# A change to a kernel

A Trainium2 kernel in raw Bass. Each change is traced through the code before it is run; then its result is given, and at the end why.

## The inputs

From the reference program:

~~~python
D_MODEL = 1024
BATCH = 1
SEQ = 256
DEPTH = 2
M_HEADS = 4
M_HEAD_DIM = 256
M_WIDTH = M_HEADS * M_HEAD_DIM
M_CHUNK = 128
CONV_WIDTH = 5
ATT_SLOTS = 8
ATT_HEAD_DIM = 64
ATT_PATTERNS = ((128, 1), (512, 4), (2048, 16))
N_PATTERNS = 3
ATT_HEADS = ATT_SLOTS * N_PATTERNS
ATT_WIDTH = ATT_HEADS * ATT_HEAD_DIM
ATT_OUT = ATT_SLOTS * ATT_HEAD_DIM
D_FF = -(-8 * D_MODEL // (3 * 256)) * 256
DN_ALPHA = (2 * DEPTH) ** 0.25
DN_BETA = (8 * DEPTH) ** -0.25
LN_EPS = 1e-5
NEG = -1e30
IN_SECTIONS = (2 * M_WIDTH, M_WIDTH, M_WIDTH, 4 * M_HEADS, 3 * ATT_WIDTH, 2 * D_MODEL)
N_IN = sum(IN_SECTIONS)
CTX_LEN = 256
GRID_W = 64
N_MIXERS = 4
MLP_HIDDEN = 4 * D_MODEL
N_MOD = 6
NORM_EPS = 1e-6
NEG_INF = -1e30
ATTN_HEADS = 16
ATTN_KV_HEADS = 4
ATTN_GROUP = ATTN_HEADS // ATTN_KV_HEADS
HEAD_DIM = D_MODEL // ATTN_HEADS
WINDOW = 128
ATTN_BLOCK = 128
ROPE_BASE = 10000.0
ROPE_AXIS_DIM = HEAD_DIM // 2
ROPE_FREQS = ROPE_AXIS_DIM // 2
GLA_HEADS = 4
GLA_VAL_DIM = D_MODEL
def setup_inputs(seed=0):
    out = dict(first_inputs(seed))
    for name, value in second_inputs(seed + 1).items():
        if name != "x":
            out[name + "_2"] = value
    return out
def setup_inputs(seed=0):
    import zlib
    import numpy as np
    out = dict(_drawn_inputs(seed))
    spreads = {}
    factors = {'conv_w': 5.326,
     'conv_b': 58.199,
     'gn_w': 8.0,
     'b_ada': 5.21,
     'g_pre_mix_2': 4.575,
     'g_post_mix_2': 6.206,
     'g_pre_mlp_2': 6.005,
     'g_post_mlp_2': 6.824,
     'attn_sink_2': 8.0,
     'gla_gate_bias_2': 3.632,
     'gla_g_norm_2': 40.021}
    for name, (base, spread) in spreads.items():
        noise = np.random.default_rng([zlib.crc32(name.encode()), seed]).standard_normal(out[name].shape)
        drawn = base * np.exp(spread * noise) if base else spread * noise
        out[name] = jnp.asarray(drawn.astype(out[name].dtype))
    for name, factor in factors.items():
        out[name] = (out[name] * factor).astype(out[name].dtype)
    return out
~~~

## The kernel

This version passes the check below. Parts that the changes do not touch are left out, as marked.

~~~python
import concourse.bass as bass
import concourse.mybir as mybir
import numpy as np
from contextlib import ExitStack
F32 = mybir.dt.float32
ALU = mybir.AluOpType
ACT = mybir.ActivationFunctionType
AX = mybir.AxisListType
P = 128
D = 1024
KD = D // P
T = 256
NT = T // P
DEPTH = 2
# ... lines 15 to 26 left out
D_FF = 2816
FFT = D_FF // P
# ... lines 29 to 35 left out
RING = 7
ORDER = (1, 2, 4, 5, 7, 6, 3)
FIRST_ORDER = (1, 2, 5, 7, 6, 3, 4)
LAST_ORDER = (1, 2, 4, 7, 6, 5, 3)
KH = KD // 2
HP = 256
CK = D + 4
ADA_SLOTS = 2
ADA_LATER = [8 + i for i in range(16)]
ADA_EARLY = (4, 8)
# ... lines 46 to 48 left out
ADA_TAIL = list(range(20, 24))
ADA_NEXT = list(range(8))
# ... lines 51 to 106 left out
NC2 = P + 2 * T + NT * 2 * T
# ... lines 108 to 131 left out
    at, out = 0, {}
# ... lines 133 to 138 left out
M, ARENA = memory([("RING", RING * KH * PW), ("ADAW", ADA_SLOTS * 2 * CK), ("CROW", 3 * CK),
# ... lines 140 to 150 left out
class Progress:
    phase = ""
    def __init__(self, engine, marks):
        self.engine, self.marks, self.count, self.phase_now = engine, marks, 0, ""
    def step(self, name=None):
        self.count += 1
        if name is not None:
            self.marks[Progress.phase, self.engine, name] = self.count
        return 1
    def drained(self, key):
        if key is None:
            return self.step()
        self.marks[Progress.phase, "drainer", key] = self.engine
        return self.step(key + " drained")
    def at(self, name):
        return self.marks.get((Progress.phase, self.engine, name), 1)
    def start(self, phase):
        self.over()
        Progress.phase, self.count, self.phase_now = phase, 0, phase
# ... lines 170 to 174 left out
def program(nc, a, out, marks):
    with ExitStack() as ctx:
        def sem(name):
            return ctx.enter_context(nc.semaphore(name))
# ... lines 179 to 181 left out
        rows1_in, rows2_in = sem("rows1_in"), sem("rows2_in")
        panel_in = [sem(f"panel{i}_in") for i in range(RING)]
# ... lines 184 to 191 left out
        params_in, prev_in, ranks_in = sem("params_in"), sem("prev_in"), sem("ranks_in")
        small_in, par2_in = sem("small_in"), sem("par2_in")
        PE, AC, DV = (Progress(n, marks) for n in ("pe", "act", "dve"))
        def area(start, *shape):
            n = int(np.prod(shape))
            v = arena[:, start:start + n]
            if len(shape) == 1:
                return v
            names = "abcd"[:len(shape)]
            return v.rearrange(f"p ({' '.join(names)}) -> p {' '.join(names)}", **dict(zip(names, shape)))
# ... lines 202 to 225 left out
        UT = area(M["UT"], KD, T)
        QK = area(M["QK"], 16, T)
        SIG = area(M["SIG"], KD, T)
        AQ = area(M["AQ"], 12, T)
        AK = area(M["AK"], 12, T)
        GT = area(M["AQ"], FFT, T)
        VM = area(M["VM"], NT, M_WIDTH)
        rows = area(M["VM"], 2, D)
        VA = area(M["VA"], NT, A_WIDTH)
        ctx_early = area(M["VA"], NT, D)
# ... lines 236 to 248 left out
        W = M["WORK"]
# ... lines 250 to 255 left out
        sg = area(W, 4, 2 * T)
# ... lines 257 to 305 left out
        g1 = G0 + 11264
# ... lines 307 to 318 left out
        def start_panel(q):
            n = START_ORDER.index(q)
            if n == 0:
                return area(M["CROW"] + CK, 2, CK)
            return area(M["QK"] + (n - 1) * 2 * CK if n < 6 else M["VA"] + (n - 6) * 2 * CK, 2, CK)
        def slot(n, k, cols):
            if cols == WIDE:
                return ring[:, n % RING, :, :].rearrange("p a b -> p (a b)").unsqueeze(1)
            return ring[:, n % RING, :k, :cols]
# ... lines 328 to 331 left out
            engine.wait_ge(act_of[stage], AC.of(stage, "end"))
            engine.wait_ge(dve_of[stage], DV.of(stage, "end"))
        def combos(stage, nh):
# ... lines 335 to 341 stand in the diff
        down_k = [half_of(min(KD, FFT - KD * kg)) for kg in range(3)]
# ... lines 343 to 348 stand in the diff
        def down_combos(kg):
            sums = {i: area(at, down_k[kg], P) for i, at in down_at.items()}
            if kg < 2:
# ... lines 352 to 359 left out
        def tile(key):
            return banks[marks.get((Progress.phase, "bank", key), 0)]
        block = ctx.enter_context(nc.Block())
        @block.tensor
        def _(pe):
            st = {"next": 0, "tenant": {}, "held": set(), "panel": 0, "free": 0}
            def open_tile(key, b=None):
                if b is None:
                    b = st["next"]
                    while b in st["held"]:
                        b = (b + 1) % 8
                    st["next"] = (b + 1) % 8
                if b in st["tenant"]:
                    drained(*st["tenant"][b])
                st["tenant"][b] = key, Progress.phase
                marks[Progress.phase, "bank", key] = b
                return banks[b]
            def mm(out, lhsT, rhs, start=True, stop=True, done=None, t=False):
                if t:
                    ins = nc.tensor.transpose(out, lhsT, rhs)
                else:
                    ins = nc.tensor.matmul(out, lhsT, rhs, start=start, stop=stop)
                if done:
                    ins.then_inc(pe_done, PE.step(done + " full"))
                elif st["free"]:
                    ins.then_inc(panels_free, st["free"])
                    st["free"] = 0
            def panel(k=KD):
                w = []
                for h in range(0, k, half_of(k)):
                    n = st["panel"]
                    st["panel"] += 1
                    pe.wait_ge(panel_in[n % RING], 16 * (n // RING + 1))
                    w += [ring[:, n % RING, i, :] for i in range(half_of(k))]
                return w
            def wide():
                n = st["panel"]
                st["panel"] += 1
                pe.wait_ge(panel_in[n % RING], 16 * (n // RING + 1))
                return ring[:, n % RING, :, :].rearrange("p a b -> p (a b)")
            def release(w):
                st["free"] += -(-len(w) // KH)
            def drained(key, stage=None):
                stage = stage or Progress.phase
                who = marks.get((stage, "drainer", key))
                if who == "act":
                    pe.wait_ge(act_of[stage], AC.of(stage, key + " drained"))
                if who == "dve":
                    pe.wait_ge(dve_of[stage], DV.of(stage, key + " drained"))
            def feature_tiles(key, w, n, x, k=KD, cols=0):
                ps = open_tile(key)
                for j in range(2):
                    for i in range(k):
                        mm(ps[:, j * T:j * T + T], w[i][:, cols + (2 * n + j) * P:cols + (2 * n + j + 1) * P], x[:, i, :],
                           start=(i == 0), stop=(i == k - 1), done=key if j == 1 and i == k - 1 else None)
# ... lines 415 to 433 left out
            def half_tiles(keys, ws, n, tt, tiles):
                for key, w in zip(keys, ws):
                    if tt == 0:
                        tiles[key] = open_tile(key)
                    ps = tiles[key]
                    for j in range(2):
                        for i in range(KD):
                            if i % 4 == 0 and j == 0:
                                drained(f"U {tt} {i // 4}")
                            mm(ps[:, j * T + tt * P:j * T + tt * P + P], w[i][:, (2 * n + j) * P:(2 * n + j + 1) * P],
                               UT[:, i, tt * P:tt * P + P], start=(i == 0), stop=(i == KD - 1),
                               done=key if tt and j == 1 and i == KD - 1 else None)
# ... lines 446 to 487 left out
            for l in range(DEPTH):
# ... lines 489 to 495 left out
                tiles, wides = {}, {}
# ... lines 497 to 578 left out
                def scores(u):
# ... lines 580 to 582 left out
                    for tt in range(NT):
                        keys = [f"SC {2 * u + e} {tt}" for e in range(2)]
                        tiles = [open_tile(k) for k in keys]
# ... lines 586 to 649 left out
                for p in range(2):
                    for name in ("GA", "GB", "WA", "WB")[2 * (p == 0):]:
# ... lines 652 to 657 left out
                        for n in range(2):
                            x, k = {"WA": (SIG, KD), "WB": (OAT, A_OUT // P)}.get(name, (UT, KD))
                            feature_tiles(f"{name} {2 * p + n}", w, n, x, k)
                        release(w)
                pe.wait_ge(dve_done, DV.at("mix 3"))
                for p in range(2):
                    w = panel()
                    for tt in range(NT):
                        token_tile(f"WO {p} {tt}", w, tt, MIX)
# ... lines 667 to 689 stand in the diff
                    for kg, kh in enumerate(down_k):
                        w = panel(2 * kh)
                        if (p, kg) == (1, 2):
                            for tt in range(NT):
                                key = f"W2 1 {tt}"
                                ps = open_tile(key)
                                for i in range(2 * kh):
                                    mm(ps[:, :], GT[:, KD * kg + i, tt * P:tt * P + P], w[i], start=(i == 0),
                                       stop=(i == 2 * kh - 1), done=key if i == 2 * kh - 1 else None)
                            release(w)
                            continue
                        q = quarters(first_of[l, "w2"] + 2 * (3 * p + kg), kh)
                        x, sums = down_tokens(kg), down_combos(kg)
                        ops = {1: (q[0], x[0]), 2: (q[1], x[2]), 4: (q[3], sums[4]), 5: (down_sum[:, :kh], sums[5]),
                               7: (q[2], sums[7]), 6: (q[0], sums[6]), 3: (q[1], x[3])}
                        if kg == 2:
                            pe.wait_ge(dve_done, DV.at("W3 10 drained"))
# ... lines 707 to 732 left out
            def normed_transposes(tag, dg, tiles, over, stage=None):
                for tt in tiles:
                    pe.wait_ge(dve_of[stage or Progress.phase], DV.of(stage or Progress.phase, f"dg {tag} {tt}"))
# ... lines 736 to 751 left out
            def mlp(tag, tiles_, extra):
# ... lines 753 to 769 left out
                for p in range(2):
                    keys = [f"{tag} out {p} {tt}" for tt in range(tiles_)]
                    tiles = [open_tile(k) for k in keys]
# ... lines 773 to 782 left out
            def operands(q, x, T1, T2, T4):
                b11, b12, b21, b22 = x
# ... lines 785 to 790 left out
            def fast_mlp(tag, l, nh, extra, seam):
                tcomb = combos(tag, nh)
                hid = area(G0, MT, 2 * nh)
                x = [UT2[:, 4 * j:4 * j + 4, nh * n:nh * n + nh] for j in range(2) for n in range(2)]
                for p in range(MLP // PW):
                    w = panel()
                    ops = operands(quarters(first_of[l, "w_mlp_in"] + 2 * p), x, *tcomb)
# ... lines 798 to 809 left out
                for p in range(2):
                    tiles = {}
                    for kg in range(MT // KD):
                        w = panel()
                        x = [hid[:, KD * kg + 4 * j:KD * kg + 4 * j + 4, nh * n:nh * n + nh] for j in range(2) for n in range(2)]
                        ops = operands(quarters(first_of[l, "w_mlp_out"] + 8 * p + 2 * kg), x, *tcomb)
# ... lines 816 to 892 left out
            def scores(t):
                pe.wait_ge(dve_done, DV.at(f"rope {t}"))
                for tt in range(2):
                    keys = [f"SL {t} {e} {tt}" for e in range(2)]
                    tiles = [open_tile(k) for k in keys]
# ... lines 898 to 901 left out
                tiles = [open_tile(k) for k in keys]
# ... lines 903 to 1119 left out
        def _(act):
            def func(out, x, f, **kw):
                return nc.scalar.activation(out, x, f, **kw)
            def drain(key, out, f=ACT.Copy):
                return nc.scalar.activation(out, tile(key)[:, :out.free_size()], f)
# ... lines 1125 to 1180 left out
            def layer_params(l):
                act.dma_start(area(par, NPAR), a["params"][l]).then_inc(params_in, 16)
                if l:
                    act.dma_start(rows[:, :, :].rearrange("p a b -> p (a b)"),
                                  a["ln_prev"][l].partition_broadcast(P)).then_inc(prev_in, 16)
            layer_params(0)
            for l in range(DEPTH):
# ... lines 1188 to 1248 left out
                def va(n):
                    act.wait_ge(pe_done, PE.at(f"VA {n} full"))
                    drain(f"VA {n}", VA[:, n % 2, PW * (n // 2):PW * (n // 2) + PW]).then_inc(
# ... lines 1252 to 1259 left out
                def turned(u):
                    for n in (2 * u, 2 * u + 1):
                        if u:
                            act.wait_ge(pe_done, PE.at(f"AV {u - 1} full"))
                        for b in range(2):
                            act.wait_ge(pe_done, PE.at(f"PT {n} {b} full"))
                            drain(f"PT {n} {b}", PT[n % 2][:, 2 * b:2 * b + 2, :].rearrange("p a b -> p (a b)")).then_inc(
                                act_done, AC.drained(f"PT {n} {b}"))
                def values(u):
                    act.wait_ge(pe_done, PE.at(f"AV {u} full"))
                    ps = tile(f"AV {u}")
                    func(by_residue(OAT[:, u, :]), in_classes(ps[:, :T]), ACT.Copy).then_inc(
                        act_done, AC.drained(f"AV {u}"))
                def opened(b, n):
                    name = ("GA", "GB")[b]
                    act.wait_ge(pe_done, PE.at(f"{name} {n} full"))
                    drain(f"{name} {n}", sg[:, 2 * (n % 2) + b, :], ACT.Sigmoid).then_inc(
# ... lines 1277 to 1286 left out
                act.dma_start(rows[:, :, :].rearrange("p a b -> p (a b)"),
                              a["ln_mid"][l].partition_broadcast(P)).then_inc(rows2_in, 16)
# ... lines 1289 to 1304 left out
                        opened(b, n)
                root_of("ln1", 0)
                act.wait_ge(dve_done, DV.at("cols U"))
                tile_modulated("U", 0, (0, 1))
                root_of("ln1", 1)
                tile_modulated("U", 1, (0,))
                act.wait_ge(dve_done, DV.at("h U"))
                layer_params(l + 1)
                act.wait_ge(dve_done, DV.at("ln1 1"))
# ... lines 1314 to 1324 stand in the diff
                    func(down_block(p, 1, 2), tile(f"W2 {p} A")[:, :2 * P].rearrange("p (a b) -> p a b", a=2),
                        ACT.Copy).then_inc(act_done, AC.step(f"W2 {p} copied"))
                if l == DEPTH - 1:
                    act.wait_ge(dve_done, DV.at("W3 10 drained"))
                    act.wait_ge(params_in, 16 + 32 * DEPTH)
# ... lines 1330 to 1332 left out
                if l == DEPTH - 1:
# ... lines 1334 to 1634 left out
        def _(dve):
            V = nc.vector
            st = {"ada": 0}
            def tt_(out, x, y, op):
                return V.tensor_tensor(out, x, y, op)
# ... lines 1640 to 1643 left out
            def ada(q, n, conds, cols=(0, 1)):
# ... lines 1645 to 1680 left out
            def affine(tag):
                dve.wait_ge(pe_done, PE.at(f"{tag} 1 1 full"))
                for tt in range(NT):
                    tt_(H[:, tt, :], H[:, tt, :], rows[:, 0, :], ALU.mult).then_inc(dve_done, DV.step())
                dve.wait_ge(dve_done, DV.count)
                for tt in range(NT):
                    tt_(H[:, tt, :], H[:, tt, :], rows[:, 1, :], ALU.add).then_inc(
                        dve_done, DV.step(f"h {tag}" if tt else None))
# ... lines 1689 to 1700 left out
            def inverse_root(r, root, v, t):
# ... lines 1702 to 1705 left out
                stt(r, t, 3.0, r, ALU.subtract, ALU.mult).then_inc(dve_done, DV.step())
                dve.wait_ge(dve_done, DV.count)
            def normalise_tile(name, tt):
# ... lines 1709 to 1717 left out
                ts(H[:, tt, :], H[:, tt, :], mv[:, tt, 0:1], rstd[:, c], ALU.subtract, ALU.mult).then_inc(
# ... lines 1719 to 1727 left out
            def normalise(name):
# ... lines 1729 to 1738 left out
                for tt in range(NT):
                    ts(H[:, tt, :], H[:, tt, :], mv[:, tt, 0:1], rstd[:, tt:tt + 1], ALU.subtract, ALU.mult).then_inc(
                        dve_done, DV.step(name if tt else None))
            def residual(key, tt, half, g, alpha=ALPHA):
# ... lines 1743 to 1748 left out
                    dve_done, DV.drained(key))
                dve.wait_ge(dve_done, DV.count)
                x = H[:, tt, PW * half:PW * half + PW]
# ... lines 1752 to 1757 stand in the diff
                a11, a12, a21, a22 = quarters(n, down_k[kg])
                s1 = down_sum[:, :down_k[kg]]
                if i == 5:
                    for m in (n, n + 1):
                        dve.wait_ge(panel_in[m % RING], 16 * (m // RING + 1))
                    if (p, kg) != (0, 0):
                        dve.wait_ge(pe_done, PE.at(f"W2 {p} {kg - 1} 5 full" if kg else f"W2 0 2 5 full"))
                    tt_(s1, a21, a22, ALU.add).then_inc(dve_done, DV.step(f"{name} w5"))
                    dve.wait_ge(dve_done, DV.count)
                    tt_(a21, a11, a21, ALU.subtract).then_inc(dve_done, DV.step(f"{name} w7"))
                elif i == 6:
                    dve.wait_ge(pe_done, PE.at(f"{name} 1 full"))
                    tt_(a11, s1, a11, ALU.subtract).then_inc(dve_done, DV.step(f"{name} w6"))
                else:
                    dve.wait_ge(pe_done, PE.at(f"{name} 2 full"))
                    dve.wait_ge(dve_done, DV.count)
                    tt_(a12, a12, a11, ALU.subtract).then_inc(dve_done, DV.step(f"{name} w3"))
            def down_token_sums(p, kg):
# ... lines 1776 to 1778 left out
                if p:
                    tt_(sums[6], b12, b11, ALU.add).then_inc(dve_done, DV.step(f"{name} x6"))
                    marks[Progress.phase, "dve", f"{name} x7"] = DV.count
                    dve.wait_ge(dve_done, DV.count)
                    tt_(sums[5], b22, sums[6], ALU.subtract).then_inc(dve_done, DV.step(f"{name} x5"))
                else:
                    tt_(sums[5], b12, b11, ALU.subtract).then_inc(dve_done, DV.step(f"{name} x5"))
                    dve.wait_ge(dve_done, DV.count)
                    tt_(sums[6], b22, sums[5], ALU.subtract).then_inc(dve_done, DV.step(f"{name} x6"))
                    tt_(sums[7], b22, b12, ALU.subtract).then_inc(dve_done, DV.step(f"{name} x7"))
                dve.wait_ge(dve_done, DV.count)
                tt_(sums[4], sums[6], b21, ALU.subtract).then_inc(dve_done, DV.step(f"{name} x4"))
# ... lines 1791 to 1799 left out
            def down_products(p):
                def read(i):
                    key, at = down_bank(p, i)
                    return tile(key)[:, at:at + 2 * P].rearrange("p (a b) -> p a b", a=2)
# ... lines 1804 to 1808 left out
                tt_(c[1, 1], c[1, 2], read(2), ALU.add).then_inc(dve_done, DV.drained(f"W2 {p} A"))
                tt_(c[1, 2], c[1, 2], read(6), ALU.add).then_inc(dve_done, DV.step())
                dve.wait_ge(dve_done, DV.count)
                tt_(c[2, 2], c[1, 2], read(7), ALU.add).then_inc(dve_done, DV.drained(f"W2 {p} C"))
                dve.wait_ge(dve_done, DV.count)
                tt_(c[2, 1], c[2, 2], read(4), ALU.subtract).then_inc(dve_done, DV.step())
                tt_(c[1, 2], c[1, 2], read(5), ALU.add).then_inc(dve_done, DV.step())
                dve.wait_ge(dve_done, DV.count)
                tt_(c[2, 2], c[2, 2], read(5), ALU.add).then_inc(dve_done, DV.drained(f"W2 {p} B"))
                tt_(c[1, 2], c[1, 2], read(3), ALU.add).then_inc(dve_done, DV.drained(f"W2 {p} D"))
# ... lines 1819 to 1935 left out
            def gate(key):
                marks[Progress.phase, "dve", key] = DV.count
            dve.sem_inc(ada_free, ADA_SLOTS)
            def ada_turn(q, conds, cols=(0, 1)):
                n = st["ada"]
                st["ada"] += cols[-1] == 1
                ada(q, n, conds, cols)
            for l in range(DEPTH):
# ... lines 1944 to 1946 left out
                turns = list(ADA_LATER)
# ... lines 1948 to 1978 left out
                turns = turns[ADA_EARLY[l]:]
# ... lines 1980 to 1989 left out
                for n in range(8):
                    dve.wait_ge(pe_done, PE.at(f"QK {n} full"))
# ... lines 1992 to 2000 left out
                    for tap in (0, 1, 3, 4):
# ... lines 2002 to 2004 left out
                        for j in range(2):
                            stt(cb[j][:, lo:hi], ps[:, j * T + lo + d:j * T + hi + d], w[j][:, tap:tap + 1], cb[j][:, lo:hi],
                                ALU.mult, ALU.add).then_inc(
                                dve_done, DV.drained(f"QK {n}" if tap == 4 and j else None))
                    marks[Progress.phase, "dve", f"conv {n}"] = DV.count
                    if n == 1:
                        dve.wait_ge(pe_done, PE.at("CS full"))
                        ps = tile("CS")
                        for d in range(2):
                            cs = ps[:, d * 32:d * 32 + 32].rearrange("p (t g) -> p t g", t=NT)[:, :, 8 * d + 4:8 * d + 8]
                            tt_(aB[:, 0, d, :, :], gz[:, :, 8 * d:8 * d + 4], cs, ALU.subtract).then_inc(dve_done, DV.step())
# ... lines 2016 to 2030 left out
                for u in range(SLOTS // 2):
# ... lines 2032 to 2045 left out
                    for n in (2 * u, 2 * u + 1):
                        dve.wait_ge(act_done, AC.at(f"slot exp {n}"))
                        V.reciprocal(att[:, n % 2, 3, :], att[:, n % 2, 2, :]).then_inc(dve_done, DV.step())
                        dve.wait_ge(dve_done, DV.count)
# ... lines 2050 to 2055 stand in the diff
                        dve.wait_ge(pe_done, PE.at(f"WA {j} full"))
                        ps = tile(f"WA {j}")
# ... lines 2058 to 2063 stand in the diff
                        ps = tile(f"WB {j}")
                        dve.wait_ge(act_done, AC.at(f"GB {j} drained"))
                        x = MIX[:, 2 * j:2 * j + 2, :].rearrange("p a b -> p (a b)")
                        tt_(sg[:, 2 * n + 1, :], ps[:, :], sg[:, 2 * n + 1, :], ALU.mult).then_inc(
# ... lines 2068 to 2101 stand in the diff
                    if kg == 0 and l == DEPTH - 1:
                        dve.wait_ge(small_in, 16)
                        dve.wait_ge(dve_done, DV.count)
                        gain_columns("X", 0, 0, True)
                        diagonal("C", dgc, xsq[:, 2:4], roots[:, 1, 2:4], rst[:, 1, 2:4], 0, 2)
                        marks[Progress.phase, "dve", "dg C"] = DV.count
                    if kg == 1 and l < DEPTH - 1:
                        dve.wait_ge(params_in, l * 32 + 48)
# ... lines 2110 to 2116 left out
                dve.wait_ge(act_done, AC.at("g2 1 drained"))
# ... lines 2118 to 2134 left out
            def post(tag, at, tiles_, rows_used, rows_sem, n, after=None, dg=None, evict=None, z=None):
                gp, _, tmp, _ = norm_places(at)
# ... lines 2137 to 2149 left out
                for tt in range(tiles_):
# ... lines 2151 to 2162 left out
                    if z is not None:
# ... lines 2164 to 2172 left out
                    if after:
                        diagonal(after, dg[:, tt:tt + 1, :], xsq[:, tt:tt + 1], roots[:, 1, tt:tt + 1], rst[:, 1, tt:tt + 1], tt)
                    if evict and tt:
# ... lines 2176 to 2239 stand in the diff
                x = [UT2[:, 4 * j:4 * j + 4, nh * n:nh * n + nh] for j in range(2) for n in range(2)]
                jobs = [(f"{tag} in {p}", first_of[l, "w_mlp_in"] + 2 * p) for p in range(MLP // PW)]
                dve.wait_ge(act_done, AC.at("Y 3 0 drained" if nh == T else "Y 1 0 drained"))
                token_sums(f"{tag}", x, tcomb, False)
                for p, (name, n) in enumerate(jobs):
                    c = {(i, m): hid[:, 4 * p + 2 * i - 2:4 * p + 2 * i, nh * (m - 1):nh * m] for i in (1, 2) for m in (1, 2)}
                    read = lambda i: tile(f"{name} {i}")[:, :2 * nh].rearrange("p (a b) -> p a b", a=2)
                    panel_sums(name, n, 6, f"{name} 1")
                    panel_sums(name, n, 3, f"{name} 2")
                    first_sum(name, c, read)
                    between(p)
                    if p + 1 < len(jobs):
                        panel_sums(*jobs[p + 1], 5, f"{name} 5")
                    for _ in product_sums(name, c, read):
# ... lines 2254 to 2257 left out
                for at, (p, kg) in enumerate(steps):
# ... lines 2259 to 2274 left out
                    if (p, kg) == (1, 2 if nh == T else 3):
                        tiles_, rows_used, sem_, count, _, _ = post
                        dve.wait_ge(act_done, AC.at("g2x 1 drained" if tiles_ == 4 else "g2 1 drained"))
# ... lines 2278 to 2285 left out
                    if kg == MT // KD - 1:
# ... lines 2287 to 2289 left out
                        read = lambda i, key=key: tile(f"{key} {i}")[:, :2 * nh].rearrange("p (a b) -> p a b", b=2 * P)
                        first_sum(key, c, read)
                tiles_, rows_used, _, _, after, dg = post
# ... lines 2293 to 2318 left out
                if after:
                    for tt in range(t):
                        modulated2(after, tt, 0)
                scaled(2)
                if after:
# ... lines 2324 to 2329 left out
            dve.wait_ge(pe_done, PE.at("X 1 1 full"))
            ps = tile("X 1 1")
            for e in range(4):
# ... lines 2333 to 2338 stand in the diff
                dve.wait_ge(dve_done, DV.count)
                tt_(turned[:, :n, :], y, sinT.unsqueeze(1).to_broadcast([P, n, T]), ALU.mult).then_inc(
                    dve_done, DV.drained(key))
# ... lines 2342 to 2376 left out
            dve.wait_ge(par2_in, 16)
# ... lines 2378 to 2390 left out
            dve.wait_ge(act_done, AC.at("g1x 1 drained"))
# ... lines 2392 to 2530 left out
        def _(sp):
# ... lines 2532 to 2551 left out
        def _(pool):
# ... lines 2553 to 2559 left out
def host_layout(inputs):
    def tiles(v):
# ... lines 2562 to 2576 left out
    conds = np.zeros((3, CK), np.float32)
    for i, n in enumerate(("c", "c_2", "c_ctx_2")):
        conds[i, :D] = f[n].reshape(D)
        conds[i, D] = 1.0
    w_ada, b_ada = (np.concatenate([f[n] for n in names]) for names in (("w_ada", "w_mod_2"), ("b_ada", "b_mod_2")))
    ada = np.zeros((2 * DEPTH, 6 * D, CK), np.float32)
# ... lines 2583 to 2585 left out
    up = np.zeros((P, 512), np.float32)
# ... lines 2587 to 2594 left out
    consts_attn, consts_gla = second_constants()
# ... lines 2596 to 2611 left out
def kernel(**inputs):
# ... lines 2613 to 2615 left out
    marks = {}
    for _ in range(2):
# ... lines 2618 to 2623 left out
~~~

## The check

Each version is built for the chip and then run in the instruction-level simulator with its race detector on. The run must end, and the outputs must be finite and agree with the reference within bounds. A version can fail by a data race, a semaphore race, a deadlock, NaN or inf, wrong values, a read of memory that it has not written, or a refusal by the build. The simulator fills memory that was never written with NaN and refuses most reads of bytes that still belong to an earlier tile.

## Change 1, to the kernel above

~~~diff
--- before.py
+++ after.py
@@ -335,7 +335,7 @@
             return [area(M["CST"] + 2 * P + KH * nh * i, KH, nh) for i in range(3)]
         wsum = area(M["CROW"], KH, 2 * P)
         first_of = {(l, w): min(n for n, j in enumerate(half_panels()) if j[:2] == (l, w))
-                    for l in range(2) for w in ("w_mlp_in", "w_mlp_out", "w2")}
+                    for l in range(2) for w in ("w_mlp_in", "w_mlp_out", "w1", "w2")}
         def quarters(n, kh=KH):
             a, b = ring[:, n % RING, :kh], ring[:, (n + 1) % RING, :kh]
             return a[:, :, :2 * P], b[:, :, :2 * P], a[:, :, 2 * P:], b[:, :, 2 * P:]
@@ -343,6 +343,16 @@
         down_sum = area(M["SIG"], KH, 2 * P)
         down_at = {5: M["SIG"] + 1024, 6: M["SIG"] + 1536, 4: M["VA"] + 2048, 7: M["VA"] + 2560}
         down_out = area(M2["UT2"], KD, 2 * T)
+        up_x = [UT[:, KH * j:KH * j + KH, P * n:P * n + P] for j in range(2) for n in range(2)]
+        up_sums = {i: area(M["QK"] + KH * P * j, KH, P) for j, i in enumerate((5, 6, 7, 4))}
+        UP = [(name, p) for p in range(5) for name in ("W1", "W3")]
+        def up_out(name, p):
+            if name == "W3":
+                return GT[:, 4 * p:4 * p + 4, :]
+            return sg[:, 2 * (p % 2):2 * (p % 2) + 2, :].rearrange("p a (b c) -> p (a b) c", b=2)
+        def up_blocks(name, p):
+            x = up_out(name, p)
+            return {(i, m): x[:, 2 * i - 2:2 * i, P * (m - 1):P * m] for i in (1, 2) for m in (1, 2)}
         def down_tokens(kg):
             kh = down_k[kg]
             return [GT[:, KD * kg + kh * j:KD * kg + kh * j + kh, P * n:P * n + P] for j in range(2) for n in range(2)]
@@ -667,23 +677,39 @@
                     release(w)
                 pe.wait_ge(dve_done, DV.at("ln1 0"))
                 tile_transposes("U", 0)
-                w1, w3, tiles = panel(), panel(), {}
-                half_tiles(("W1 0", "W3 0"), (w1, w3), 0, 0, tiles)
+                def up(name, p, order):
+                    q = quarters(first_of[l, "w1"] + 2 * UP.index((name, p)))
+                    ops = {1: (q[0], up_x[0]), 2: (q[1], up_x[2]), 4: (q[3], up_sums[4]), 5: (down_sum, up_sums[5]),
+                           7: (q[2], up_sums[7]), 6: (q[0], up_sums[6]), 3: (q[1], up_x[3])}
+                    for i in order:
+                        key = f"{name} {p} {i}"
+                        ps = open_tile(key)
+                        if i in (4, 5, 6, 7):
+                            pe.wait_ge(dve_done, DV.at(f"U x{i}"))
+                        if i in (5, 7, 6, 3):
+                            pe.wait_ge(dve_done, DV.at(f"{name} {p} w{i}"))
+                        for e in range(2):
+                            for k in range(KH):
+                                mm(ps[:, e * P:e * P + P], ops[i][0][:, k, e * P:e * P + P], ops[i][1][:, k, :], start=(k == 0),
+                                   stop=(k == KH - 1), done=key if e and k == KH - 1 else None)
+                w1, w3 = panel(), panel()
+                drained("U 0 0")
+                drained("U 0 1")
+                for name in ("W1", "W3"):
+                    up(name, 0, FIRST_ORDER[:2])
                 pe.wait_ge(dve_done, DV.at("ln1 1"))
                 tile_transposes("U", 1)
-                half_tiles(("W1 0", "W3 0"), (w1, w3), 0, 1, tiles)
-                feature_tiles("W1 1", w1, 1, UT)
-                feature_tiles("W3 1", w3, 1, UT)
+                for name, w in (("W1", w1), ("W3", w3)):
+                    up(name, 0, FIRST_ORDER[2:])
+                    release(w)
+                for name, p in UP[2:]:
+                    w = panel()
+                    up(name, p, ORDER)
+                    release(w)
+                w1, w3 = panel(), panel()
+                feature_tiles("W1 10", w1, 0, UT)
+                feature_tiles("W3 10", w3, 0, UT)
                 release(w1 + w3)
-                j = 2
-                for p in range(1, 6):
-                    w1, w3 = panel(), None
-                    for n in range(2 if p < 5 else 1):
-                        feature_tiles(f"W1 {j}", w1, n, UT)
-                        w3 = w3 or panel()
-                        feature_tiles(f"W3 {j}", w3, n, UT)
-                        j += 1
-                    release(w1 + w3)
                 gate_row("g2", adac[:, 5, :])
                 for p in range(2):
                     tiles = {}
@@ -1314,11 +1340,27 @@
                 act.dma_start(ctx_early, a["ctx"].rearrange("(t p) n -> p t n", p=P)).then_inc(params_in, 16)
                 if l == DEPTH - 1:
                     act.dma_start(area(M["CST"] + 2 * P, NC2), a["consts_attn"]).then_inc(par2_in, 16)
-                for j in range(FFT // 2):
-                    if j >= 4:
-                        act.wait_ge(dve_done, DV.at(f"W3 {j - 4} drained"))
-                    act.wait_ge(pe_done, PE.at(f"W1 {j} full"))
-                    drain(f"W1 {j}", sg[:, j % 4, :], ACT.Silu).then_inc(act_done, AC.drained(f"W1 {j}"))
+                def first_up(name, p):
+                    if name == "W1" and p >= 2:
+                        act.wait_ge(dve_done, DV.at(f"up {p - 2}"))
+                    act.wait_ge(pe_done, PE.at(f"{name} {p} 1 full"))
+                    func(up_blocks(name, p)[1, 2], tile(f"{name} {p} 1")[:, :2 * P].rearrange("p (a b) -> p a b", a=2),
+                        ACT.Copy).then_inc(act_done, AC.drained(f"{name} {p} 1"))
+                first_up("W1", 0)
+                for p in range(5):
+                    if p == 0:
+                        first_up("W3", 0)
+                    for i, m in ((1, 1), (2, 1), (2, 2), (1, 2)):
+                        act.wait_ge(dve_done, DV.at(f"W1 {p} c{i}{m}"))
+                        x = up_blocks("W1", p)[i, m]
+                        func(x, x, ACT.Silu).then_inc(act_done, AC.step(f"gated {p}" if (i, m) == (1, 2) else None))
+                    if p:
+                        first_up("W3", p)
+                    if p < 4:
+                        first_up("W1", p + 1)
+                act.wait_ge(dve_done, DV.at("up 3"))
+                act.wait_ge(pe_done, PE.at("W1 10 full"))
+                drain("W1 10", sg[:, 2, :], ACT.Silu).then_inc(act_done, AC.drained("W1 10"))
                 gate_row("g2", 1)
                 def first_product(p):
                     act.wait_ge(pe_done, PE.at(f"W2 {p} {2 - p} 2 full"))
@@ -1752,6 +1794,82 @@
                 stt(x, x, alpha, lnt[:, n % 2, :], ALU.mult, ALU.add).then_inc(dve_done, DV.step())
                 dve.wait_ge(dve_done, DV.count)
                 V.bn_stats(stats[:, 12 * tt + 6 * half:12 * tt + 6 * half + 6], x).then_inc(dve_done, DV.step())
+            def panel_sums(name, n, i, after, wsum=wsum):
+                a11, a12, a21, a22 = quarters(n)
+                if i == 5:
+                    for m in (n, n + 1):
+                        dve.wait_ge(panel_in[m % RING], 16 * (m // RING + 1))
+                    if after:
+                        dve.wait_ge(pe_done, PE.at(f"{after} full"))
+                    tt_(wsum, a21, a22, ALU.add).then_inc(dve_done, DV.step(f"{name} w5"))
+                    dve.wait_ge(dve_done, DV.count)
+                    tt_(a21, a11, a21, ALU.subtract).then_inc(dve_done, DV.step(f"{name} w7"))
+                elif i == 6:
+                    dve.wait_ge(pe_done, PE.at(f"{after} full"))
+                    tt_(a11, wsum, a11, ALU.subtract).then_inc(dve_done, DV.step(f"{name} w6"))
+                else:
+                    dve.wait_ge(pe_done, PE.at(f"{after} full"))
+                    dve.wait_ge(dve_done, DV.count)
+                    tt_(a12, a12, a11, ALU.subtract).then_inc(dve_done, DV.step(f"{name} w3"))
+            def token_sums(name, x, tcomb, again, T7=None):
+                (b11, b12, b21, b22), (T1, T2, T4) = x, tcomb
+                dve.wait_ge(dve_done, DV.count)
+                if again:
+                    tt_(T2, b12, b11, ALU.add).then_inc(dve_done, DV.step(f"{name} x6"))
+                    marks[Progress.phase, "dve", f"{name} x7"] = DV.count
+                    dve.wait_ge(dve_done, DV.count)
+                    tt_(T1, b22, T2, ALU.subtract).then_inc(dve_done, DV.step(f"{name} x5"))
+                else:
+                    tt_(T1, b12, b11, ALU.subtract).then_inc(dve_done, DV.step(f"{name} x5"))
+                    dve.wait_ge(dve_done, DV.count)
+                    tt_(T2, b22, T1, ALU.subtract).then_inc(dve_done, DV.step(f"{name} x6"))
+                    tt_(b12 if T7 is None else T7, b22, b12, ALU.subtract).then_inc(dve_done, DV.step(f"{name} x7"))
+                dve.wait_ge(dve_done, DV.count)
+                tt_(T4, T2, b21, ALU.subtract).then_inc(dve_done, DV.step(f"{name} x4"))
+            def first_sum(name, c, read):
+                dve.wait_ge(act_done, AC.at(f"{name} 1 drained"))
+                dve.wait_ge(pe_done, PE.at(f"{name} 2 full"))
+                tt_(c[1, 1], c[1, 2], read(2), ALU.add).then_inc(dve_done, DV.drained(f"{name} 2"))
+                marks[Progress.phase, "dve", f"{name} c11"] = DV.count
+            def product_sums(name, c, read):
+                dve.wait_ge(pe_done, PE.at(f"{name} 6 full"))
+                dve.wait_ge(dve_done, DV.count)
+                tt_(c[1, 2], c[1, 2], read(6), ALU.add).then_inc(dve_done, DV.drained(f"{name} 6"))
+                dve.wait_ge(dve_done, DV.count)
+                dve.wait_ge(pe_done, PE.at(f"{name} 7 full"))
+                tt_(c[2, 2], c[1, 2], read(7), ALU.add).then_inc(dve_done, DV.drained(f"{name} 7"))
+                dve.wait_ge(dve_done, DV.count)
+                dve.wait_ge(pe_done, PE.at(f"{name} 4 full"))
+                tt_(c[2, 1], c[2, 2], read(4), ALU.subtract).then_inc(dve_done, DV.drained(f"{name} 4"))
+                marks[Progress.phase, "dve", f"{name} c21"] = DV.count
+                yield
+                dve.wait_ge(pe_done, PE.at(f"{name} 5 full"))
+                tt_(c[1, 2], c[1, 2], read(5), ALU.add).then_inc(dve_done, DV.step())
+                tt_(c[2, 2], c[2, 2], read(5), ALU.add).then_inc(dve_done, DV.drained(f"{name} 5"))
+                marks[Progress.phase, "dve", f"{name} c22"] = DV.count
+                yield
+                dve.wait_ge(pe_done, PE.at(f"{name} 3 full"))
+                dve.wait_ge(dve_done, DV.count)
+                tt_(c[1, 2], c[1, 2], read(3), ALU.add).then_inc(dve_done, DV.drained(f"{name} 3"))
+                marks[Progress.phase, "dve", f"{name} c12"] = DV.count
+            def up_panel(at):
+                name, p = UP[at]
+                key = f"{name} {p}"
+                n = first_of[l, "w1"] + 2 * at
+                c = up_blocks(name, p)
+                read = lambda i: tile(f"{key} {i}")[:, :2 * P].rearrange("p (a b) -> p a b", a=2)
+                panel_sums(key, n, 6, f"{key} 1", down_sum)
+                panel_sums(key, n, 3, f"{key} 2", down_sum)
+                first_sum(key, c, read)
+                if at + 1 < len(UP):
+                    panel_sums("{} {}".format(*UP[at + 1]), n + 2, 5, f"{key} 5", down_sum)
+                for _ in product_sums(key, c, read):
+                    pass
+                if name == "W3":
+                    dve.wait_ge(act_done, AC.at(f"gated {p}"))
+                    dve.wait_ge(dve_done, DV.count)
+                    x = up_out("W3", p)
+                    tt_(x, x, up_out("W1", p), ALU.mult).then_inc(dve_done, DV.step(f"up {p}"))
             def down_sums(p, kg, i):
                 n = first_of[l, "w2"] + 2 * (3 * p + kg)
                 name = f"W2 {p} {kg}"
@@ -2050,6 +2168,14 @@
                         for tt in range(NT):
                             ts(SC[n % 2][:, tt, :], SC[n % 2][:, tt, :], att[:, n % 2, 3, tt:tt + 1], None, ALU.mult).then_inc(
                                 dve_done, DV.step(f"probs {n}" if tt else None))
+                beside = iter([(q, [("ada", 0)]) for q in ADA_TAIL] +
+                              [(q, [("next", 0)] if l + 1 < DEPTH else [("next", 1), ("nextx", 2)]) for q in ADA_NEXT])
+                def beside_mix(n):
+                    for _ in range(n):
+                        q, conds = next(beside)
+                        ada_turn(q, conds)
+                        if q == ADA_TAIL[-1]:
+                            gate("g2")
                 for p in range(2):
                     for n in range(2):
                         j = 2 * p + n
@@ -2058,6 +2184,7 @@
                         dve.wait_ge(act_done, AC.at(f"GA {j} drained"))
                         tt_(MIX[:, 2 * j:2 * j + 2, :].rearrange("p a b -> p (a b)"), ps[:, :], sg[:, 2 * n, :], ALU.mult).then_inc(
                             dve_done, DV.drained(f"WA {j}"))
+                        beside_mix(1 if j < 3 else 0)
                     for n in range(2):
                         j = 2 * p + n
                         dve.wait_ge(pe_done, PE.at(f"WB {j} full"))
@@ -2068,34 +2195,33 @@
                             dve_done, DV.drained(f"WB {j}"))
                         dve.wait_ge(dve_done, DV.count)
                         tt_(x, x, sg[:, 2 * n + 1, :], ALU.add).then_inc(dve_done, DV.step(f"mix {j}"))
+                        beside_mix({0: 1, 1: 5, 2: 0, 3: 3}[j])
                 columns("U", 3)
+                panel_sums("W1 0", first_of[l, "w1"], 5, None, down_sum)
                 for half in range(2):
                     for tt in range(NT):
                         residual(f"WO {half} {tt}", tt, half, 0)
                         if half:
                             normalise_tile("ln1", tt)
                 tile_modulated("U", 1, (1,))
-                dve.wait_ge(rows2_in, 16 * (l + 1))
-                affine("U")
-                for j in range(FFT // 2):
-                    dve.wait_ge(pe_done, PE.at(f"W3 {j} full"))
-                    ps = tile(f"W3 {j}")
-                    dve.wait_ge(act_done, AC.at(f"W1 {j} drained"))
-                    tt_(GT[:, 2 * j:2 * j + 2, :].rearrange("p a b -> p (a b)"), ps[:, :], sg[:, j % 4, :], ALU.mult).then_inc(
-                        dve_done, DV.drained(f"W3 {j}"))
-                    if j < 2:
-                        for q in turns[2 * j:2 * j + 2]:
-                            ada_turn(q, [("ada", 0)])
-                        if j == 1:
-                            gate("g2")
-                    elif j < 6:
-                        for q in range(2 * j - 4, 2 * j - 2):
-                            ada_turn(q, [("next", 0)] if l + 1 < DEPTH else [("next", 1), ("nextx", 2)])
-                    elif j < 10 and l == DEPTH - 1:
-                        for q in range(2 * j - 4, 2 * j - 2):
-                            ada_turn(q, [("ada", 1), ("adax", 2)])
-                    if j == 8:
+                dve.wait_ge(act_done, AC.at("U 1 0 drained"))
+                token_sums("U", up_x, [up_sums[i] for i in (5, 6, 4)], False, up_sums[7])
+                for at in range(len(UP)):
+                    up_panel(at)
+                    if at == 0:
+                        dve.wait_ge(rows2_in, 16 * (l + 1))
+                        affine("U")
+                    if l == DEPTH - 1 and 2 <= at < 6:
+                        ada_turn(6 + at, [("ada", 1), ("adax", 2)])
+                        if at == 5:
+                            gate("next g1")
+                            gate("next g1x")
+                    if at == 7:
                         down_token_sums(0, 0)
+                dve.wait_ge(pe_done, PE.at("W3 10 full"))
+                dve.wait_ge(act_done, AC.at("W1 10 drained"))
+                tt_(GT[:, 20:22, :].rearrange("p a b -> p (a b)"), tile("W3 10")[:, :], sg[:, 2, :], ALU.mult).then_inc(
+                    dve_done, DV.drained("W3 10"))
                 down_sums(0, 0, 5)
                 for kg in range(3):
                     down_step(0, kg)
@@ -2176,64 +2302,6 @@
                         evict(tt - 1)
                 if evict:
                     evict(tiles_ - 1)
-            def panel_sums(name, n, i, after):
-                a11, a12, a21, a22 = quarters(n)
-                if i == 5:
-                    for m in (n, n + 1):
-                        dve.wait_ge(panel_in[m % RING], 16 * (m // RING + 1))
-                    if after:
-                        dve.wait_ge(pe_done, PE.at(f"{after} full"))
-                    tt_(wsum, a21, a22, ALU.add).then_inc(dve_done, DV.step(f"{name} w5"))
-                    dve.wait_ge(dve_done, DV.count)
-                    tt_(a21, a11, a21, ALU.subtract).then_inc(dve_done, DV.step(f"{name} w7"))
-                elif i == 6:
-                    dve.wait_ge(pe_done, PE.at(f"{after} full"))
-                    tt_(a11, wsum, a11, ALU.subtract).then_inc(dve_done, DV.step(f"{name} w6"))
-                else:
-                    dve.wait_ge(pe_done, PE.at(f"{after} full"))
-                    dve.wait_ge(dve_done, DV.count)
-                    tt_(a12, a12, a11, ALU.subtract).then_inc(dve_done, DV.step(f"{name} w3"))
-            def token_sums(name, x, tcomb, again):
-                (b11, b12, b21, b22), (T1, T2, T4) = x, tcomb
-                dve.wait_ge(dve_done, DV.count)
-                if again:
-                    tt_(T2, b12, b11, ALU.add).then_inc(dve_done, DV.step(f"{name} x6"))
-                    marks[Progress.phase, "dve", f"{name} x7"] = DV.count
-                    dve.wait_ge(dve_done, DV.count)
-                    tt_(T1, b22, T2, ALU.subtract).then_inc(dve_done, DV.step(f"{name} x5"))
-                else:
-                    tt_(T1, b12, b11, ALU.subtract).then_inc(dve_done, DV.step(f"{name} x5"))
-                    dve.wait_ge(dve_done, DV.count)
-                    tt_(T2, b22, T1, ALU.subtract).then_inc(dve_done, DV.step(f"{name} x6"))
-                    tt_(b12, b22, b12, ALU.subtract).then_inc(dve_done, DV.step(f"{name} x7"))
-                dve.wait_ge(dve_done, DV.count)
-                tt_(T4, T2, b21, ALU.subtract).then_inc(dve_done, DV.step(f"{name} x4"))
-            def first_sum(name, c, read):
-                dve.wait_ge(act_done, AC.at(f"{name} 1 drained"))
-                dve.wait_ge(pe_done, PE.at(f"{name} 2 full"))
-                tt_(c[1, 1], c[1, 2], read(2), ALU.add).then_inc(dve_done, DV.drained(f"{name} 2"))
-                marks[Progress.phase, "dve", f"{name} c11"] = DV.count
-            def product_sums(name, c, read):
-                dve.wait_ge(pe_done, PE.at(f"{name} 6 full"))
-                dve.wait_ge(dve_done, DV.count)
-                tt_(c[1, 2], c[1, 2], read(6), ALU.add).then_inc(dve_done, DV.drained(f"{name} 6"))
-                dve.wait_ge(dve_done, DV.count)
-                dve.wait_ge(pe_done, PE.at(f"{name} 7 full"))
-                tt_(c[2, 2], c[1, 2], read(7), ALU.add).then_inc(dve_done, DV.drained(f"{name} 7"))
-                dve.wait_ge(dve_done, DV.count)
-                dve.wait_ge(pe_done, PE.at(f"{name} 4 full"))
-                tt_(c[2, 1], c[2, 2], read(4), ALU.subtract).then_inc(dve_done, DV.drained(f"{name} 4"))
-                marks[Progress.phase, "dve", f"{name} c21"] = DV.count
-                yield
-                dve.wait_ge(pe_done, PE.at(f"{name} 5 full"))
-                tt_(c[1, 2], c[1, 2], read(5), ALU.add).then_inc(dve_done, DV.step())
-                tt_(c[2, 2], c[2, 2], read(5), ALU.add).then_inc(dve_done, DV.drained(f"{name} 5"))
-                marks[Progress.phase, "dve", f"{name} c22"] = DV.count
-                yield
-                dve.wait_ge(pe_done, PE.at(f"{name} 3 full"))
-                dve.wait_ge(dve_done, DV.count)
-                tt_(c[1, 2], c[1, 2], read(3), ALU.add).then_inc(dve_done, DV.drained(f"{name} 3"))
-                marks[Progress.phase, "dve", f"{name} c12"] = DV.count
             def fast_mlp(tag, l, nh, between, post):
                 tcomb = combos(tag, nh)
                 hid = area(G0, MT, 2 * nh)
@@ -2333,6 +2401,8 @@
                 ft = 4 + e
                 ts(UT2[:, ft, P:2 * P], ps[:, e * P:e * P + P], colX[:, 0, ft:ft + 1], adac[:, 0, ft:ft + 1], ALU.mult,
                    ALU.add).then_inc(dve_done, DV.drained("X 1 1" if e == 3 else None))
+            for q in range(12, 16):
+                ada_turn(q, [("ada", 1), ("adax", 2)])
             def rope(key, x, n):
                 dve.wait_ge(pe_done, PE.at(f"{key} full"))
                 y = tile(key)[:, :n * T].rearrange("p (a b) -> p a b", a=n)
~~~

### Trace

**Step 1. The hunks in order.**
- Names: `first_of` gains "w1". New names are `up_x` (views of UT), `up_sums` (four blocks of 512 floats from QK), `UP`, `up_out` and `up_blocks` (sg for W1, GT for W3).
- PE: `half_tiles` and ten of the eleven feature-tile pairs become seven-product panels `up(name, p, order)`. The W1 10 / W3 10 pair stays.
- ACT: eleven Silu drains become `first_up` copies, in-place Silu on four blocks per panel, and one plain drain for W1 10.
- DVE helpers: `panel_sums`, `token_sums`, `first_sum` and `product_sums` move up, with parameters `wsum` and `T7`. `up_panel` is new.
- DVE mix loop: twelve ada turns are taken from `beside`.
- DVE after mix: an early `panel_sums("W1 0", ...)`, then `token_sums`, then the `up_panel` loop. `affine("U")` moves from before the loop to after `up_panel(0)`. Some ada turns and gates move.
- Old helper definitions are removed. Four ada turns (12 to 15) go after the X 1 1 drain.

**Step 2. Are the seven products the right algebra?** `quarters` gives a11, a12, a21, a22, and `up_x` is b11, b12, b21, b22.
- Left operands: S1 = a21+a22 in `down_sum`; a21 becomes a11-a21; a11 becomes S1-a11; a12 becomes a12-(S1-a11).
- Right operands: T1 = b12-b11, T2 = b22-T1, T7 = b22-b12, T4 = T2-b21.
- `ops` pairs 1 with (a11, b11), 2 with (a12, b21), 5 with (S1, T1), 6 with (S1-a11, T2), 7 with (a11-a21, T7), 4 with (a22, T4) and 3 with (modified a12, b22).
- `product_sums` forms c12 = P1+P6+P5+P3, c21 = P1+P6+P7-P4 and c22 = P1+P6+P7+P5.

This is Winograd's form, and it is right.

**Step 3. Shapes and extents.** `sg[:, 2*(p%2):+2]` is 2 x 512, viewed as 4 x 256. Block (i, m) is 2 x 128, which matches 256 columns of a bank. W3 with p=4 writes GT rows 16 to 19, and W3 10 writes rows 20 and 21 of 22. `up_sums` ends at QK+2048 of 4096. All fit.

**Step 4. Is the early write to `down_sum` (SIG, first 1024 floats) a race with the WA products that read SIG?** DVE has already passed `pe.wait`-side marks "WA 3 full" and "WB 3 full" in its own mix loop, so the last SIG matmul is complete. Later refills wait on `after` = "{key} 5". For panel 9 followed by `down_sums(0, 0, 5)`, which has no PE wait of its own at (0, 0), `product_sums` has already waited "W3 4 5 full". No race here.

**Step 5. Can the early `panel_sums` get its ring slots?** It waits `panel_in` for halves n and n+1. The WO panels are n-4 to n-1, WB is n-5 (its release count is one), and WA is n-7 and n-6. WA's release rides on a WB matmul, so both slots free without the WO residuals. The SP issue lines are left out.

**Step 6. Weight overwrites.** w6 writes a11 after "1 full", and w3 writes a12 after "2 full" plus a wait on DVE's own count. The w7 write to a21 comes after S1 has landed through `dve.wait_ge(dve_done, DV.count)`. PE waits `w{i}` for 5, 7, 6 and 3, and `U x{i}` for 4 to 7. These are ordered.

**Step 7. sg reuse.** `first_up("W1", p)` waits "up p-2" from p=2. W1 10 uses sg[:, 2], last owned by p=3, and waits "up 3". Before its first write to sg or GT, ACT also passes `act.wait_ge(dve_done, DV.at("ln1 1"))`, which is after "mix 3". The reuse is covered.

**Step 8. Ada counts.** The WA places take 1+1+1+0 = 3 turns and the WB places take 1+5+0+3 = 9, twelve in all, equal to 4 tail plus 8 next. In the last layer `6 + at` for at = 2 to 5 gives 8 to 11, and 12 to 15 follow in the next phase. The loader and the readers of "next g1" are left out, so this part cannot be closed further.

**Step 9. `affine("U")` now runs after `up_panel(0)`. Does anything wait for it that `up_panel(0)` needs?** `affine` increments `dve_done` with `DV.step(f"h {tag}" if tt else None)`, so it defines the mark "h U". ACT's printed stream, contiguous up to the diffed hunk, is:

`tile_modulated("U", 1, (0,))`
`act.wait_ge(dve_done, DV.at("h U"))`
`layer_params(l + 1)`
`act.wait_ge(dve_done, DV.at("ln1 1"))`

After it come the `ctx_early` DMA and `first_up("W1", 0)`. The diff leaves the "h U" wait where it is. It protects `rows`: `layer_params` reloads them by DMA, and `affine` reads them.

**Step 10. Follow DVE for layer 0 by hand.**
- DVE finishes the residuals, `tile_modulated("U", 1, (1,))`, the wait for "U 1 0 drained" and `token_sums`. None of these needs ACT beyond its U drains, which precede the "h U" wait.
- In `up_panel(0)`, key is "W1 0". `panel_sums` 6 waits "W1 0 1 full" and 3 waits "W1 0 2 full". PE issues both from `FIRST_ORDER[:2]` = (1, 2), so both arrive.
- `first_sum` then executes `dve.wait_ge(act_done, AC.at("W1 0 1 drained"))`.
- The only increment that brings `act_done` to that value is the `AC.drained(f"{name} {p} 1")` of `first_up("W1", 0)`, behind ACT's "h U" wait.
- ACT's target is the count of the second add in `affine("U")`. `dve_done` is cumulative within the phase, and that instruction stands after all of `up_panel(0)` in DVE's stream. The counts before it, those of `token_sums` and w6/w3 included, are smaller.

ACT waits for DVE's affine and DVE waits for ACT's first copy. That is a closed cycle.

**Step 11. Could a default or another engine break the cycle?** `at` returns 1 only for a missing mark. Both marks are recorded, and the build loop runs twice so that forward marks resolve. PE increments neither `act_done` nor `dve_done`, and its work cannot substitute. In the old code `affine("U")` stood before the W3 loop and needed only `rows2_in` and "U 1 1 full". The ACT DMA of `ln_mid` stands in program order before the "h U" wait, so that order was acyclic. The Trainium skill's debugging page names an unsatisfiable set of semaphore waits as a usual cause of a kernel-level hang.

**Step 12. Would anything fail sooner?** The mix-loop ada turns run earlier. Their chunks 0 and 1 differ from the chunks 3 and 4 that `columns("U", 3)` takes. The `"w1"` key relies on `half_panels`, which is left out, and its printed siblings use the same naming. No certain earlier fault appears.

**Step 13. Weighing.** The cycle of steps 9 and 10 is met in layer 0 on every schedule, before any output exists. The arithmetic and buffer reuse otherwise hold as far as printed. The forecast is a hang: DVE stopped in `first_sum` of W1 0 and ACT stopped on "h U".

Verdict before the run: it deadlocks (chance of passing: 4 in 100).

### Result

The version deadlocked.

~~~text
DeadlockException: Deadlock detected!
simulate(): machine quiescent with 5 timeline(s) still parked — deadlock:
  Core 0: DVE waits for ACT, ACT waits for DVE.
  Core 0: DVE is stuck at I-10797 (EventSemaphore, just before kernel.py:1681): act_done layer 0 (Sem104) is 143 and must be >= 144. ACT I-8511 (Activation, kernel.py:1148) would add 1, but comes 3 instructions after I-8506, where ACT is stuck; 36 more instructions would add to it.
  Core 0: ACT is stuck at I-8506 (DMACopy, kernel.py:1208): dve_done layer 0 (Sem108) is 444 and must be >= 457. DVE I-10798 (TensorTensor, kernel.py:1681) would add 1, but comes 1 instruction after I-10797, where DVE is stuck; 201 more instructions would add to it.
  Core 0: PE is stuck at I-1382 (EventSemaphore, just before kernel.py:391): act_done layer 0 (Sem104) is 143 and must be >= 144. ACT I-8511 (Activation, kernel.py:1148) would add 1, but comes 3 instructions after I-8506, where ACT is stuck; 36 more instructions would add to it.
  Core 0: SP is stuck at I-15003 (DMACopy, kernel.py:2613): panels_free (Sem121) is 59 and must be >= 60. PE I-1414 (Matmult, kernel.py:391) would add 2, but comes 29 instructions after I-1382, where PE is stuck; 108 more instructions would add to it.
  Core 0: PL is stuck at I-15478 (DMACopy, kernel.py:2629): ada_free (Sem132) is 26 and must be >= 27. DVE I-11308 (EventSemaphore, just before kernel.py:1685) would add 1, but comes 311 instructions after I-10797, where DVE is stuck; 63 more instructions would add to it.
~~~

## Trying a fix

Steps 9 and 10 name it: DVE needs act_done 144 in first_sum, and ACT needs dve_done 457, 13 steps beyond 444. Moving `affine("U")` behind `up_panel(0)` set it off. The repair can order the affine before that panel's ACT wait; after `token_sums` suffices.

~~~diff
--- before.py
+++ after.py
@@ -2207,9 +2207,8 @@
                 dve.wait_ge(act_done, AC.at("U 1 0 drained"))
                 token_sums("U", up_x, [up_sums[i] for i in (5, 6, 4)], False, up_sums[7])
+                dve.wait_ge(rows2_in, 16 * (l + 1))
+                affine("U")
                 for at in range(len(UP)):
                     up_panel(at)
-                    if at == 0:
-                        dve.wait_ge(rows2_in, 16 * (l + 1))
-                        affine("U")
                     if l == DEPTH - 1 and 2 <= at < 6:
                         ada_turn(6 + at, [("ada", 1), ("adax", 2)])
~~~

The affine needs only `rows2_in` and "U 1 1 full". Its DMA precedes ACT's "h U" wait, and PE reaches that transpose with only products 1 and 2 behind it. ACT can then reach `first_up`. The bank rotation and the Silu handshakes trace forward without a second cycle. The remaining risk is a race or stale gate among the moved ada turns, whose loader and readers are left out. Chance of passing: 84 in 100.

The patched version passed the check.

The check now passes, so in the simulator nothing stood behind the cycle; the patched version was not run on a chip. The patch cures the fault: `affine("U")` again precedes each wait that ACT's first copy must meet. It gives up one part of the change, the affine behind panel 0, so that panel's DVE sums now wait for it. Moving ACT's "h U" wait and its loads behind the first copies is another place.

## Why change 1 failed

The rule comes from the code: an increment cannot meet a semaphore wait if it stands behind that wait in a cycle. In the passing kernel `affine("U")` came before DVE's first wait on a W1 drain, so ACT's "h U" wait was met before DVE needed anything issued after it. A chip would hang too, since the Trainium skill's debugging page lists unsatisfiable semaphore waits as a cause; not run.

The trace in hindsight. The forecast was right. Steps 9 and 10 decided it, and the run of the patched version bears them out.

Step 1 is false in "ten of the eleven feature-tile pairs": the old code had ten such pairs, W1/W3 1 to 10, and nine were replaced, besides the `half_tiles` pair. Step 12's "Their chunks 0 and 1" leaves out four of the twelve turns, `ADA_TAIL` 20 to 23, which gate g2 and so likely fill chunk 5; its conclusion against chunks 3 and 4 stands.

Step 10's "None of these needs ACT beyond its U drains" is not shown by the printed lines: ACT's `root_of("ln1", 0)` and `root_of("ln1", 1)` likely feed `normalise_tile`. Both are printed before the "h U" wait, and the message shows DVE past both, so the cycle stands.

Steps 5, 8 and 12 rested partly on left-out lines. The passing run of the patched version settles them for the simulator, and it supports the algebra and the buffer reuse, which the patch does not touch.

To carry over. When a block that sets a mark moves later in one engine's stream, list every wait on that mark elsewhere. Check that no instruction behind such a wait feeds a wait that now stands ahead of the block.
